# A change to a kernel

A Trainium2 kernel in Tile. Each change is traced through the code before it is run; then its result is given, and at the end why.

## The inputs

From the reference program:

~~~python
D_MODEL = 1024
BATCH = 1
SEQ = 2048
DEPTH = 2
N_A_LAYERS = DEPTH // 2
N_B_LAYERS = DEPTH - N_A_LAYERS
GLA_HEADS = 4
GLA_KEY_DIM = D_MODEL // 2
GLA_VAL_DIM = D_MODEL
GLA_HEAD_K = GLA_KEY_DIM // GLA_HEADS
GLA_HEAD_V = GLA_VAL_DIM // GLA_HEADS
GLA_GATE_RANK = 16
GLA_GATE_NORMALIZER = 16.0
GLA_CHUNK = 64
GLA_SPLITS = [GLA_KEY_DIM, 2 * GLA_KEY_DIM, 2 * GLA_KEY_DIM + GLA_VAL_DIM, 2 * GLA_KEY_DIM + 2 * GLA_VAL_DIM]
GLA_IN_DIM = 2 * GLA_KEY_DIM + 2 * GLA_VAL_DIM + GLA_GATE_RANK
SB_HEADS = 16
SB_HEAD_DIM = D_MODEL // SB_HEADS
SB_WIDTH = SB_HEADS * SB_HEAD_DIM
SB_QBLOCK = 128
RMS_EPS = 1e-6
kernel_name = 'yoco_gla_stickbreaking_adaln'
_first_inputs = setup_inputs
_narrow_inputs = setup_inputs
~~~

The reference program's inputs, by name, type and shape:

~~~text
x: float32 [1, 2048, 1024]
c: float32 [1, 1024]
norm_gain: float32 [2, 1024]
w_ada: float32 [2, 1024, 3072]
b_ada: float32 [2, 3072]
gla_w_in: float32 [1, 1024, 3088]
gla_w_gk2: float32 [1, 16, 512]
gla_b_gk: float32 [1, 512]
gla_o_gain: float32 [1, 256]
gla_w_out: float32 [1, 1024, 1024]
kv_gain: float32 [1024]
kv_w_ada: float32 [1024, 2048]
kv_b_ada: float32 [2048]
w_kv: float32 [1024, 2048]
sb_w_in: float32 [1, 1024, 2048]
sb_w_out: float32 [1, 1024, 1024]
final_gain: float32 [1024]
~~~

## The kernel

This version passes the check below.

~~~python
from contextlib import ExitStack
import numpy as np
import concourse.bass as bass
import concourse.tile as tile
from concourse import mybir
from concourse._compat import with_exitstack
F32 = mybir.dt.float32
F32R = mybir.dt.float32r
AF = mybir.ActivationFunctionType
ALU = mybir.AluOpType
PSUM = bass.MemoryType.PSUM
DRAM = bass.MemoryType.DRAM
P = 128
D = 1024
KT = D // P
SEQ = 2048
TG = 512
NG = SEQ // TG
GH = 4
GV = 256
SBP = 8
EPS = 1e-6
VECS = (("c", 8), ("b_ada", 48), ("norm_gain", 16), ("kv_b_ada", 16), ("kv_gain", 8),
        ("final_gain", 8), ("b_gk", 4), ("o_gain", 2))
GN = 16.0
QS = 128.0 ** -0.5
SCALE_B = 64.0 ** -0.5
@with_exitstack
def yoco_kernel(ctx: ExitStack, tc: tile.TileContext, I: dict, O: dict):
    nc = tc.nc
    cpool = ctx.enter_context(tc.tile_pool(name="cpool", bufs=1))
    act = ctx.enter_context(tc.tile_pool(name="act", bufs=12))
    wraw = ctx.enter_context(tc.tile_pool(name="wraw", bufs=3))
    wsp = ctx.enter_context(tc.tile_pool(name="wsp", bufs=10))
    m4 = ctx.enter_context(tc.tile_pool(name="m4", bufs=14))
    m2 = ctx.enter_context(tc.tile_pool(name="m2", bufs=22))
    pl = ctx.enter_context(tc.tile_pool(name="pl", bufs=4, space=PSUM))
    pz = ctx.enter_context(tc.tile_pool(name="pz", bufs=2, space=PSUM))
    pw = ctx.enter_context(tc.tile_pool(name="pw", bufs=2, space=PSUM))
    po = pl
    dram = ctx.enter_context(tc.tile_pool(name="dram", bufs=1, space=DRAM))
    def t2(name, dt=F32):
        return m2.tile([P, TG], dt, tag="m2", name=name)
    def t4(name, shape, dt=F32):
        return m4.tile(shape, dt, tag="m4", name=name)
    def tact(name):
        return act.tile([P, 2, TG], F32R, tag="act", name=name)
    def bank(pool, name):
        return pool.tile([P, 512], F32, tag=pool.name, name=name)
    ctx.enter_context(tc.manual_schedule(engines={mybir.EngineType.PE}))
    ident = cpool.tile([P, P], F32, tag="ident", name="ident")
    nc.gpsimd.memset(ident, 1.0)
    nc.gpsimd.affine_select(ident, ident, pattern=[[-1, P]], compare_op=ALU.is_equal,
                            fill=0.0, base=0, channel_multiplier=1)
    mean_d = cpool.tile([P, P], F32, tag="mean_d", name="mean_d")
    nc.vector.memset(mean_d, 1.0 / D)
    mean_v = cpool.tile([P, P], F32, tag="mean_v", name="mean_v")
    nc.vector.memset(mean_v, 1.0 / GV)
    ones = cpool.tile([P, 1], F32, tag="ones", name="ones")
    nc.vector.memset(ones, 1.0)
    epsc = cpool.tile([P, 1], F32, tag="epsc", name="epsc")
    nc.vector.memset(epsc, EPS)
    vecs = cpool.tile([P, sum(n for _, n in VECS)], F32, tag="vecs", name="vecs")
    nc.sync.dma_start(vecs, I["vecs"])
    off, V = 0, {}
    for name, n in VECS:
        V[name] = vecs[:, off:off + n]
        off += n
    c_col, b_ada, norm_gain = V["c"], V["b_ada"], V["norm_gain"]
    kv_b_ada, kv_gain, final_gain = V["kv_b_ada"], V["kv_gain"], V["final_gain"]
    b_gk, o_gain = V["b_gk"], V["o_gain"]
    s_col = cpool.tile([P, KT], F32, tag="s_col", name="s_col")
    nc.scalar.activation(s_col, c_col, AF.Sigmoid)
    nc.vector.tensor_tensor(s_col, s_col, c_col, op=ALU.mult)
    mods = {}
    def load_half(name, src, hf):
        raw = wraw.tile([P, 4, 256], F32, tag="wraw", name=f"wr_{name}_{hf}")
        nc.sync.dma_start(raw, src[:, 4 * hf:4 * hf + 4, :])
        hi = wsp.tile([P, 4, 256], F32R, tag="wsp", name=f"wh_{name}_{hf}")
        lo = wsp.tile([P, 4, 256], F32R, tag="wsp", name=f"wl_{name}_{hf}")
        return raw, hi, lo
    def load_split(name, src):
        out = []
        for hf in range(2):
            raw, hi, lo = load_half(name, src, hf)
            nc.scalar.activation(hi, raw, AF.Copy)
            nc.vector.tensor_tensor(lo, raw, hi.bitcast(F32), op=ALU.subtract)
            out += [(hi[:, j], lo[:, j]) for j in range(4)]
        return out
    def load_scaled(name, src, out, mod, acc):
        a, b = mod
        for hf in range(2):
            raw, hi, lo = load_half(name, src, hf)
            out += [(hi[:, j], lo[:, j]) for j in range(4)]
            for j in range(4):
                kt = 4 * hf + j
                s = a[:, kt:kt + 1]
                nc.scalar.activation(hi[:, j], raw[:, j], AF.Copy, scale=s)
                nc.vector.scalar_tensor_tensor(lo[:, j], raw[:, j], s, hi[:, j].bitcast(F32),
                                               op0=ALU.mult, op1=ALU.subtract)
                s = b[:, kt:kt + 1]
                if kt == 0:
                    nc.vector.tensor_scalar(acc, raw[:, j], s, None, op0=ALU.mult)
                else:
                    nc.vector.scalar_tensor_tensor(acc, raw[:, j], s, acc, op0=ALU.mult, op1=ALU.add)
                yield
    def mm3(out, w, blk, x, order=range(KT), first=True, last=True):
        end = len(order) - 1
        for i, kt in enumerate(order):
            hi, lo = w[kt]
            hi = hi[:, blk * P:(blk + 1) * P]
            lo = lo[:, blk * P:(blk + 1) * P]
            nc.tensor.matmul(out, hi, x[kt][0], start=first and i == 0, stop=False)
            nc.tensor.matmul(out, hi, x[kt][1], start=False, stop=False)
            nc.tensor.matmul(out, lo, x[kt][0], start=False, stop=last and i == end)
            yield
    def urgent():
        return tc.high_priority(offset=1000)
    def result(gen):
        while True:
            try:
                next(gen)
            except StopIteration as e:
                return e.value
    def run(gen):
        for _ in gen:
            pass
    def chain(*gens):
        for x in gens:
            yield from x
    def weave(main, *sides):
        for i, _ in enumerate(main):
            for gen, start, every in sides:
                if i >= start and (i - start) % every == 0:
                    next(gen, None)
    def sumsq_steps(name, xs):
        acc = t2(f"ss_{name}")
        for i, x in enumerate(xs):
            if i == 0:
                nc.scalar.activation(acc, x, AF.Square)
            else:
                s = t2(f"sq_{name}_{i}")
                nc.scalar.activation(s, x, AF.Square)
                nc.vector.tensor_tensor(acc, acc, s, op=ALU.add)
            yield
        return acc
    def rstd(name, sq, mean):
        ms = bank(po, f"ms_{name}")
        sq = sq if isinstance(sq, list) else [sq]
        for i, x in enumerate(sq):
            nc.tensor.matmul(ms, mean, x, start=i == 0, stop=i == len(sq) - 1)
        r = t2(f"r_{name}")
        q = t2(f"rq_{name}")
        nc.scalar.activation(r, ms, AF.Ln, bias=epsc)
        nc.scalar.activation(r, r, AF.Exp, scale=-0.5)
        nc.scalar.activation(q, r, AF.Square)
        nc.vector.scalar_tensor_tensor(q, ms, epsc, q, op0=ALU.add, op1=ALU.mult)
        nc.vector.tensor_scalar(q, q, -0.5, 1.5, op0=ALU.mult, op1=ALU.add)
        nc.vector.tensor_tensor(r, r, q, op=ALU.mult)
        return r
    def split(hi, lo, src):
        nc.scalar.activation(hi, src, AF.Copy)
        nc.vector.tensor_tensor(lo, src, hi.bitcast(F32), op=ALU.subtract)
        return hi, lo
    def ada_rows(name, w, j, pool):
        acc = t4(f"aa_{name}_{j}", [P, D])
        for kt in range(KT):
            raw = pool.tile([P, D], F32, tag=pool.name, name=f"wa_{name}_{j}_{kt}")
            nc.sync.dma_start(raw, w[kt * P:(kt + 1) * P, j * D:(j + 1) * D])
            s = s_col[:, kt:kt + 1]
            if kt == 0:
                nc.vector.tensor_scalar(acc, raw, s, None, op0=ALU.mult)
            else:
                nc.vector.scalar_tensor_tensor(acc, raw, s, acc, op0=ALU.mult, op1=ALU.add)
            yield
        return acc
    def ada_sum(pc, acc):
        for f in range(8):
            nc.tensor.matmul(pc[:, f:f + 1], acc[:, f * P:(f + 1) * P], ones, start=True, stop=True)
    def new_cond(name, n):
        mods[name] = cpool.tile([P, 8 * n], F32, tag=f"cond_{name}", name=f"cond_{name}")
        return mods[name]
    def ada(name, w, b, j0, n):
        cond = new_cond(name, n)
        for j in range(n):
            acc = yield from ada_rows(name, w, j0 + j, wraw)
            for _ in range(3):
                yield
            pc = bank(po, f"pc_{name}_{j}")
            ada_sum(pc, acc)
            nc.vector.tensor_tensor(cond[:, 8 * j:8 * j + 8], pc[:, 0:8],
                                    b[:, 8 * (j0 + j):8 * (j0 + j) + 8], op=ALU.add)
            yield
    def modulation(name, gain, cond):
        a = cpool.tile([P, KT], F32, tag=f"a_{name}", name=f"a_{name}")
        nc.vector.scalar_tensor_tensor(a, cond[:, 8:16], 1.0, gain, op0=ALU.add, op1=ALU.mult)
        return a, cond[:, 0:8]
    x1_d = [dram.tile([P, KT, TG], F32, tag=f"x1_{g}", name=f"x1_{g}") for g in range(NG)]
    xn_d = [dram.tile([P, KT, 2, TG], F32, tag=f"xn_{g}", name=f"xn_{g}") for g in range(NG)]
    og_d = [dram.tile([P, SBP, TG], F32, tag=f"og_{g}", name=f"og_{g}") for g in range(NG)]
    def load_x(g, i, name="x"):
        t = t4(f"{name}_{g}_{i}", [P, 2, TG])
        nc.sync.dma_start(t, I["x"][g][:, 2 * i:2 * i + 2, :])
        return [t[:, 0], t[:, 1]]
    def normed_in(T):
        r = rstd(f"x{T.g}", T.ss, mean_d)
        yield
        yield
        for i in range(4):
            xs = load_x(T.g, i, "xx")
            for j in range(2):
                modulate(T, 2 * i + j, xs[j], r)
                yield
    def modulate(T, kt, src, r):
        a, b = mods["l0m"]
        a, b = a[:, kt:kt + 1], b[:, kt:kt + 1]
        name = f"h_{T.g}_{kt}"
        h = tact(name) if kt < 4 else t4(name, [P, 2, TG], F32R)
        xn = t2(f"xn_{T.g}_{kt}")
        if r is not None:
            nc.vector.tensor_tensor(xn, src, r, op=ALU.mult)
            src = xn
        if r is None and kt % 2:
            nc.vector.tensor_scalar(xn, src, a, b, op0=ALU.mult, op1=ALU.add)
        else:
            nc.scalar.activation(xn, src, AF.Identity, bias=b, scale=a)
        T.hs.append(split(h[:, 0], h[:, 1], xn))
    def start():
        T = start_group(0)
        xs = sum((load_x(0, i) for i in range(4)), [])
        sq = []
        for kt in range(KT):
            sq.append(t2(f"sq_x0_{kt}"))
            nc.scalar.activation(sq[kt], xs[kt], AF.Square)
        r = rstd("x0", sq, mean_d)
        for kt in range(KT):
            eng = nc.gpsimd if kt % 2 else nc.vector
            eng.tensor_tensor(xs[kt], xs[kt], r, op=ALU.mult)
        w = I["w_ada"][0]
        accs = [None, None]
        accs[0] = yield from ada_rows("l0", w, 0, act)
        cond = new_cond("l0", 2)
        pc = bank(po, "pc_l0")
        rows = ada_rows("l0", w, 1, act)
        for _ in range(4):
            next(rows)
        ada_sum(pc[:, 0:8], accs[0])
        accs[1] = yield from rows
        ada_sum(pc[:, 8:16], accs[1])
        with urgent():
            nc.vector.tensor_tensor(cond, pc[:, 0:16], b_ada[:, 0:16], op=ALU.add)
            mods["l0m"] = modulation("l0", norm_gain[:, 0:8], cond)
        gate_weights()
        ahead.append(next(blocks))
        for kt in range(KT):
            modulate(T, kt, xs[kt], None)
        return T
    masks = cpool.tile([P, 2, TG], mybir.dt.bfloat16, tag="masks", name="masks")
    nc.gpsimd.memset(masks, 1.0)
    nc.gpsimd.memset(masks[:, 0].rearrange("p (c t) -> p c t", t=64)[:, :, 0:1], 0.0)
    nc.gpsimd.memset(masks[:, 1].rearrange("p (c t) -> p c t", t=128)[:, :, 0:1], 0.0)
    states = [t4(f"state{i}", [P, GH, GV]) for i in range(2)]
    nc.gpsimd.memset(states[0], 0.0)
    lrw = cpool.tile([P, KT, 32], F32R, tag="lrw", name="lrw")
    gk2 = cpool.tile([32, 512], F32, tag="gk2", name="gk2")
    def gate_weights():
        raw = m2.tile([P, KT, 16], F32, tag="m2", name="lrw_raw")
        nc.sync.dma_start(raw, I["w_lr"])
        nc.scalar.activation(lrw[:, :, 0:16], raw, AF.Copy)
        nc.vector.tensor_tensor(lrw[:, :, 16:32], raw, lrw[:, :, 0:16].bitcast(F32), op=ALU.subtract)
        nc.sync.dma_start(gk2[0:16], I["w_gk2"])
        nc.sync.dma_start(gk2[16:32], I["w_gk2"])
    def gate_low_rank(T):
        pr = bank(po, f"plr_{T.g}")
        for kt in range(KT):
            nc.tensor.matmul(pr[0:32], lrw[:, kt], T.hs[kt][0], start=kt == 0, stop=False)
            nc.tensor.matmul(pr[0:32], lrw[:, kt], T.hs[kt][1], start=False, stop=kt == KT - 1)
        T.lr = t2(f"lr_{T.g}")
        with urgent():
            nc.vector.tensor_copy(T.lr[0:32], pr[0:32])
    def gate(T, h):
        n = f"{T.g}_{h}"
        u = bank(po, f"u_{n}")
        nc.tensor.matmul(u, gk2[:, h * P:(h + 1) * P], T.lr[0:32], start=True, stop=True)
        bg = b_gk[:, h:h + 1]
        gk = t2(f"gk_{n}")
        e = t2(f"e_{n}")
        nc.vector.tensor_scalar(gk, u, bg, 0.0, op0=ALU.add, op1=ALU.min)
        nc.scalar.activation(e, u, AF.Abs, bias=bg)
        nc.scalar.activation(e, e, AF.Exp, scale=-1.0)
        nc.scalar.activation(e, e, AF.Ln, bias=1.0)
        nc.vector.tensor_tensor(gk, gk, e, op=ALU.subtract)
        b64 = e
        b128 = t2(f"b128_{n}")
        b64c = b64.rearrange("p (c t) -> p c t", t=64)
        b128c = b128.rearrange("p (c t) -> p c t", t=128)
        nc.vector.tensor_tensor_scan(b64, masks[:, 0], gk, 0.0, ALU.mult, ALU.add)
        nc.vector.tensor_tensor_scan(b128, masks[:, 1], gk, 0.0, ALU.mult, ALU.add)
        bl = m2.tile([P, 8], F32, tag="bl", name=f"bl_{n}", bufs=2)
        nc.vector.tensor_scalar(bl[:, 0:4], b128c[:, :, 127], 1.0 / GN, None, op0=ALU.mult)
        nc.vector.tensor_scalar(bl[:, 4:8], b64c[:, 0::2, 63], 1.0 / GN, None, op0=ALU.mult)
        G = Piece()
        G.ke, G.kf, G.kn, G.qe, G.qf = gk, t2(f"kf_{n}"), t2(f"kn_{n}"), b64, b128
        nc.scalar.activation(G.ke, b64, AF.Exp, scale=-1.0 / GN)
        for s in range(4):
            nc.scalar.activation(G.kf[:, s * P:(s + 1) * P], b128[:, s * P:(s + 1) * P], AF.Exp,
                                 bias=bl[:, s:s + 1], scale=-1.0 / GN)
            nc.scalar.activation(G.kn[:, s * 64:(s + 1) * 64], b64c[:, 2 * s, :], AF.Exp,
                                 bias=bl[:, 4 + s:5 + s], scale=-1.0 / GN)
        nc.scalar.activation(G.qe, b64, AF.Exp, scale=1.0 / GN)
        nc.scalar.activation(G.qf, b128, AF.Exp, scale=1.0 / GN)
        G.dec = m2.tile([P, 4], F32, tag="dec", name=f"dec_{n}", bufs=3)
        nc.scalar.activation(G.dec, bl[:, 0:4], AF.Exp)
        T.G[h] = G
    def qkv(T, h):
        n = f"{T.g}_{h}"
        wv = next_weight()
        v = t4(f"v_{n}", [P, 4, GV])
        for half in range(2):
            pv = bank(pl, f"pv_{n}_{half}")
            for s in range(2):
                tb = 2 * half + s
                o = pv[:, s * GV:(s + 1) * GV]
                for kt in range(KT):
                    hi, lo = wv[kt]
                    xh = T.hs[kt][0][:, tb * P:(tb + 1) * P]
                    xl = T.hs[kt][1][:, tb * P:(tb + 1) * P]
                    nc.tensor.matmul(o, xh, hi, start=kt == 0, stop=False)
                    nc.tensor.matmul(o, xh, lo, start=False, stop=False)
                    nc.tensor.matmul(o, xl, hi, start=False, stop=kt == KT - 1)
                    if kt % 2:
                        yield
            with urgent():
                nc.scalar.activation(v[:, 2 * half:2 * half + 2], pv, AF.Copy)
        wkq = next_weight()
        G = T.G[h]
        G.v = v
        pk = bank(pl, f"pk_{n}")
        yield from mm3(pk, wkq, 0, T.hs)
        with urgent():
            nc.vector.tensor_tensor(G.ke, pk, G.ke, op=ALU.mult)
            kn = G.kn[:, 0:256].rearrange("p (c t) -> p c t", t=64)
            nc.vector.tensor_tensor(kn, pk.rearrange("p (c t) -> p c t", t=64)[:, 0::2, :], kn, op=ALU.mult)
            nc.vector.tensor_tensor(G.kf, pk, G.kf, op=ALU.mult)
        pq = bank(pl, f"pq_{n}")
        yield from mm3(pq, wkq, 1, T.hs)
        with urgent():
            nc.vector.scalar_tensor_tensor(G.qe, pq, QS, G.qe, op0=ALU.mult, op1=ALU.mult)
            nc.vector.scalar_tensor_tensor(G.qf, pq, QS, G.qf, op0=ALU.mult, op1=ALU.mult)
    def gla(T, h):
        n = f"{T.g}_{h}"
        G = T.G.pop(h)
        psc = bank(pw, f"psc_{n}")
        for s in range(4):
            c0 = s * P
            nc.tensor.matmul(psc[:, c0:c0 + P], G.ke[:, c0:c0 + P], G.qe[:, c0:c0 + P], start=True, stop=True)
            nc.tensor.matmul(psc[0:64, c0 + 64:c0 + P], G.kn[:, s * 64:(s + 1) * 64],
                             G.qe[:, c0 + 64:c0 + P], start=True, stop=True)
            yield
        sc = t2(f"sc_{n}")
        with urgent():
            nc.scalar.activation(sc, psc, AF.Copy)
        sc3 = sc.rearrange("p (c t) -> p c t", t=P)
        nc.gpsimd.affine_select(sc3, sc3, pattern=[[0, 4], [1, P]], compare_op=ALU.is_ge,
                                fill=0.0, base=0, channel_multiplier=-1)
        pkt = bank(pw, f"pkt_{n}")
        for s in range(4):
            nc.tensor.transpose(pkt[:, s * P:(s + 1) * P], G.kf[:, s * P:(s + 1) * P], ident)
        kft = t2(f"kft_{n}")
        with urgent():
            nc.vector.tensor_copy(kft, pkt)
        for _ in range(T.gap):
            yield
        pos = [bank(pz, f"po_{n}_{v2}") for v2 in range(2)]
        old, new = states[T.g % 2][:, h], states[(T.g + 1) % 2][:, h]
        part = t4(f"st_{n}", [P, 3, GV])
        st = [old] + [part[:, i] for i in range(3)] + [new]
        for s in range(4):
            cols = slice(s * P, (s + 1) * P)
            for v2 in range(2):
                nc.tensor.matmul(pos[v2][:, cols], G.v[:, s, v2 * P:(v2 + 1) * P], sc[:, cols],
                                 start=s == 0, stop=False)
            if s % 2 == 0:
                pst = bank(pw, f"pst_{n}_{s}")
            inc = pst[:, (s % 2) * GV:(s % 2 + 1) * GV]
            nc.tensor.matmul(inc, kft[:, cols], G.v[:, s], start=True, stop=True)
            with urgent():
                nc.vector.scalar_tensor_tensor(st[s + 1], st[s], G.dec[:, s:s + 1], inc,
                                               op0=ALU.mult, op1=ALU.add)
            yield
        for _ in range(T.gap - 2):
            yield
        for s in range(4):
            cols = slice(s * P, (s + 1) * P)
            for v2 in range(2):
                nc.tensor.matmul(pos[v2][:, cols], st[s][:, v2 * P:(v2 + 1) * P], G.qf[:, cols],
                                 start=False, stop=s == 3)
            yield
        with urgent():
            ss = result(sumsq_steps(f"o{n}", pos))
        for _ in range(T.gap - 2):
            yield
        r = rstd(f"o{n}", ss, mean_v)
        on = t4(f"on_{n}", [P, 2, TG])
        for v2 in range(2):
            nc.vector.scalar_tensor_tensor(on[:, v2], pos[v2], o_gain[:, v2:v2 + 1], r,
                                           op0=ALU.mult, op1=ALU.mult)
        T.on[h] = on
        yield
    def out_gate(T, h):
        n = f"{T.g}_{h}"
        wg = next_weight()
        for v2 in range(2):
            pg = bank(pl, f"pg_{n}_{v2}")
            yield from mm3(pg, wg, v2, T.hs)
            sg = t2(f"sg_{n}_{v2}")
            nc.scalar.activation(sg, pg, AF.Sigmoid)
            nc.vector.tensor_tensor(sg, pg, sg, op=ALU.mult)
            T.sg[h, v2] = sg
    def gated(T, h):
        on = T.on.pop(h)
        for v2 in range(2):
            sg = T.sg.pop((h, v2))
            nc.vector.tensor_tensor(sg, on[:, v2], sg, op=ALU.mult)
            og = tact(f"og_{T.g}_{h}_{v2}")
            T.og.append(split(og[:, 0], og[:, 1], sg))
    def out_proj(T):
        g = T.g
        gt = mods["g0"]
        T.x1 = []
        for fp in range(4):
            w = next_weight()
            x1 = t4(f"x1_{g}_{fp}", [P, 2, TG])
            nc.sync.dma_start(x1, I["x"][g][:, 2 * fp:2 * fp + 2, :])
            py = [bank(pl, f"py_{g}_{2 * fp + j}") for j in range(2)]
            for hf in range(2) if fp == 0 else ():
                for j in range(2):
                    yield from mm3(py[j], w, j, T.og, range(4 * hf, 4 * hf + 4), hf == 0, hf == 1)
            for j in range(2):
                f = 2 * fp + j
                if fp:
                    yield from mm3(py[j], w, j, T.og)
                nc.vector.scalar_tensor_tensor(x1[:, j], py[j], gt[:, f:f + 1], x1[:, j],
                                               op0=ALU.mult, op1=ALU.add)
                T.x1.append(x1[:, j])
            nc.sync.dma_start(x1_d[g][:, 2 * fp:2 * fp + 2, :], x1)
    def normed_out(T):
        g = T.g
        ss = yield from sumsq_steps(f"y{g}", T.x1)
        for _ in range(10):
            yield
        r = rstd(f"y{g}", ss, mean_d)
        for f in range(KT):
            nc.vector.tensor_tensor(T.x1[f], T.x1[f], r, op=ALU.mult)
            xn = tact(f"x1n_{g}_{f}")
            split(xn[:, 0], xn[:, 1], T.x1[f])
            nc.sync.dma_start(xn_d[g][:, f], xn.bitcast(F32))
            yield
    class Piece:
        pass
    def start_group(g):
        T = Piece()
        T.g, T.hs, T.G, T.on, T.sg, T.og = g, [], {}, {}, {}, []
        T.gap = 8
        return T
    def squares_in(T):
        T.ss = yield from sumsq_steps(f"x{T.g}", (x for i in range(4) for x in load_x(T.g, i)))
    def call(f, *a):
        f(*a)
        yield
    def weight_blocks():
        for g in range(NG):
            seq = [("v", 0), ("kq", 0), ("v", 1), ("kq", 1), ("v", 2), ("kq", 2), ("g", 0),
                   ("v", 3), ("kq", 3), ("g", 1), ("g", 2), ("g", 3)] + [("out0", i) for i in range(4)]
            for kind, i in seq:
                yield load_split(f"{kind}{g}_{i}", I["w_" + kind][i])
    blocks = weight_blocks()
    ahead = []
    def next_weight():
        if not ahead:
            ahead.append(next(blocks))
        w = ahead.pop()
        n = next(blocks, None)
        if n is not None:
            ahead.append(n)
        return w
    sides = []
    def spawn(gen, delay=0, every=1):
        sides.append([gen, delay, every])
        return gen
    def play(main):
        for _ in main:
            for f in list(sides):
                if f[1] > 0:
                    f[1] -= 1
                else:
                    f[1] = f[2] - 1
                    try:
                        next(f[0])
                    except StopIteration:
                        sides.remove(f)
    def heads(T):
        for h in range(GH):
            while T.ready <= h:
                yield
            yield from gla(T, h)
    def gates(T):
        for h in range(GH):
            while h not in T.on or (h, 1) not in T.sg:
                yield
            gated(T, h)
            yield
    def is_ready(T):
        T.ready += 1
        yield
    def layer0():
        T = result(start())
        after = iter(())
        slow = ada("g0", I["w_ada"][0], b_ada, 2, 1)
        for g in range(NG):
            gate_low_rank(T)
            T.ready = 0
            spawn(slow, 3, 8)
            spawn(call(gate, T, 0), 1)
            spawn(after, 6, 2)
            mix, gat = spawn(heads(T)), spawn(gates(T))
            N = start_group(g + 1) if g + 1 < NG else None
            for h, g_h in ((0, ()), (1, ()), (2, (0,)), (3, (1, 2, 3))):
                if h + 1 < GH:
                    spawn(call(gate, T, h + 1), 20)
                yield from qkv(T, h)
                spawn(is_ready(T), 5)
                for i in g_h:
                    if i == 2 and N:
                        spawn(squares_in(N), 2, 2)
                    yield from out_gate(T, i)
            run(mix)
            run(gat)
            into = normed_in(N) if N else prepare_pair(0)
            spawn(into, 4, 5 if N else 4)
            yield from out_proj(T)
            run(into)
            run(slow)
            after = normed_out(T)
            if g == 0:
                slow = ada("kv", I["kv_w_ada"], kv_b_ada, 0, 2)
            if g == 1:
                mods["kvm"] = modulation("kv", kv_gain, mods["kv"])
                slow = ada("l1", I["w_ada"][1], b_ada[:, 24:48], 0, 3)
            if g == 2:
                mods["l1m"] = modulation("l1", norm_gain[:, 8:16], mods["l1"])
                mods["g1"] = mods["l1"][:, 16:24]
            T = N
        last.append(after)
    A, B = slice(0, 64), slice(64, 128)
    def new_weights(p):
        W = Piece()
        W.acc = t2(f"wacc_{p}").rearrange("p (i f) -> p i f", i=2)
        W.w, W.bias = {}, [None, None]
        return W
    def pair_weights(p, W, i):
        which, m = (("w_kv", "kvm"), ("w_qg", "l1m"))[i]
        W.w[which] = []
        return load_scaled(f"{which}{p}", I[which][p], W.w[which], mods[m], W.acc[:, i])
    def pair_bias(p, W, i):
        if W.bias[i] is None:
            pb = bank(pl, f"pb_{p}_{i}")
            W.bias[i] = m2.tile([P, 2], F32, tag="wbias", name=f"wbias_{p}_{i}", bufs=4)
            for j in range(2):
                nc.tensor.matmul(pb[:, j:j + 1], W.acc[:, i, j * P:(j + 1) * P], ones,
                                 start=True, stop=True)
            nc.vector.tensor_copy(W.bias[i], pb[:, 0:2])
        return W.bias[i][:, 0:1], W.bias[i][:, 1:2]
    LIN_STEPS = 4 * KT + 1
    def pair_linear(p, g, W, Ls):
        L = Piece()
        prev = Ls[g - 1] if g else None
        Ls.append(L)
        xs = []
        for kt in range(KT):
            x = tact(f"xb_{p}_{g}_{kt}")
            nc.sync.dma_start(x.bitcast(F32), xn_d[g][:, kt])
            xs.append((x[:, 0], x[:, 1]))
        n = f"{p}_{g}"
        pv = bank(pl, f"lv_{n}")
        yield from mm3(pv, W.w["w_kv"], 1, xs)
        bk, bv = pair_bias(p, W, 0)
        vt = t2(f"vt_{n}")
        nc.scalar.activation(vt, pv, AF.Identity, bias=bv)
        L.last = m2.tile([P, 1], F32, tag="vlast", name=f"vl_{n}", bufs=2)
        nc.gpsimd.tensor_copy(L.last, vt[:, TG - 1:TG])
        dv = t2(f"dv_{n}")
        nc.vector.tensor_tensor(dv[:, 1:], vt[:, 1:], vt[:, 0:TG - 1], op=ALU.subtract)
        if prev is None:
            nc.gpsimd.tensor_copy(dv[:, 0:1], vt[:, 0:1])
        else:
            nc.gpsimd.tensor_tensor(dv[:, 0:1], vt[:, 0:1], prev.last, op=ALU.subtract)
        pk = bank(pl, f"lk_{n}")
        yield from mm3(pk, W.w["w_kv"], 0, xs)
        L.k = t4(f"k_{n}", [P, 2, TG], F32R)
        nc.scalar.activation(L.k[A, 0], pk[A], AF.Identity, bias=bk[A])
        nc.scalar.activation(L.k[B, 1], pk[B], AF.Identity, bias=bk[B])
        nc.vector.scalar_tensor_tensor(L.k[B, 0], pk[A], bk[A], L.k[A, 0].bitcast(F32),
                                       op0=ALU.add, op1=ALU.subtract)
        nc.vector.scalar_tensor_tensor(L.k[A, 1], pk[B], bk[B], L.k[B, 1].bitcast(F32),
                                       op0=ALU.add, op1=ALU.subtract)
        pq = bank(pl, f"lq_{n}")
        yield from mm3(pq, W.w["w_qg"], 0, xs)
        bq, bgt = pair_bias(p, W, 1)
        L.q = t4(f"q_{n}", [P, 2, TG], F32R)
        L.ql = t2(f"ql_{n}", F32R)
        nc.scalar.activation(L.q[A, 0], pq[A], AF.Identity, bias=bq[A])
        nc.scalar.activation(L.q[B, 1], pq[B], AF.Identity, bias=bq[B])
        nc.gpsimd.dma_start(L.q[B, 0].bitcast(F32), L.q[A, 0].bitcast(F32))
        nc.gpsimd.dma_start(L.q[A, 1].bitcast(F32), L.q[B, 1].bitcast(F32))
        nc.vector.scalar_tensor_tensor(L.ql[A], pq[A], bq[A], L.q[A, 0].bitcast(F32),
                                       op0=ALU.add, op1=ALU.subtract)
        nc.vector.scalar_tensor_tensor(L.ql[B], pq[B], bq[B], L.q[B, 1].bitcast(F32),
                                       op0=ALU.add, op1=ALU.subtract)
        pg = bank(pl, f"lg_{n}")
        for i, _ in enumerate(mm3(pg, W.w["w_qg"], 1, xs)):
            yield
            if i == 5:
                pd = bank(pl, f"pd_{n}")
                for s in range(4):
                    nc.tensor.transpose(pd[:, s * P:(s + 1) * P], dv[:, s * P:(s + 1) * P], ident)
                L.v = t4(f"v2_{n}", [P, 4, 2, 2, 64], F32R)
                pd4 = pd.rearrange("p (s h d) -> p s h d", s=4, h=2)
                nc.scalar.activation(L.v[:, :, :, 0], pd4, AF.Copy)
                nc.vector.tensor_tensor(L.v[:, :, :, 1], pd4, L.v[:, :, :, 0].bitcast(F32), op=ALU.subtract)
        L.g = t2(f"g_{n}")
        nc.scalar.activation(L.g, pg, AF.Sigmoid, bias=bgt)
        nc.vector.scalar_tensor_tensor(L.g, pg, bgt, L.g, op0=ALU.add, op1=ALU.mult)
    class Unit:
        def __init__(self, p, g, h, c, Ls, before):
            self.p, self.g, self.h, self.c = p, g, h, c
            self.Ls, self.before = Ls, before
            self.diag = c == g
            self.n = f"{p}_{g}_{h}_{c}"
            self.S, self.split = [], []
        def scores(self, tb):
            L, h, diag = self.Ls[self.g], self.h, self.diag
            k = self.Ls[self.c].k
            mine = slice(64 * h, 64 * h + 64)
            w = (tb + 1) * P if diag else TG
            tcol = slice(tb * P, (tb + 1) * P)
            z = bank(pz, f"z_{self.n}_{tb}")[:, 0:w]
            nc.tensor.matmul(z, L.q[:, h, tcol], k[:, h, 0:w], start=True, stop=False)
            nc.tensor.matmul(z, L.ql[mine, tcol], k[mine, h, 0:w], start=False, stop=True)
            s_ = t2(f"S_{self.n}_{tb}")
            s = s_[:, 0:w]
            nc.scalar.activation(s, z, AF.Sigmoid, scale=SCALE_B)
            nc.scalar.activation(z, z, AF.Sigmoid, scale=-SCALE_B)
            if diag:
                nc.gpsimd.affine_select(s[:, w - P:], s[:, w - P:], pattern=[[-1, P]],
                                        compare_op=ALU.is_gt, fill=0.0, base=0, channel_multiplier=1)
            nc.vector.tensor_tensor_scan(s[:, ::-1], z[:, ::-1], s[:, ::-1],
                                         0.0 if diag else self.before.S[tb][:, 0:1], ALU.mult, ALU.add)
            self.S.append(s_)
        def turn(self, sb):
            t0 = sb if self.diag else 0
            pt = bank(pw, f"pt_{self.n}_{sb}")
            for tb in range(t0, 4):
                nc.tensor.transpose(pt[:, tb * P:(tb + 1) * P], self.S[tb][:, sb * P:(sb + 1) * P], ident)
            hi = t2(f"sh_{self.n}_{sb}", F32R)[:, t0 * P:]
            lo = t2(f"sl_{self.n}_{sb}", F32R)[:, t0 * P:]
            nc.scalar.activation(hi, pt[:, t0 * P:], AF.Copy)
            nc.vector.tensor_tensor(lo, pt[:, t0 * P:], hi.bitcast(F32), op=ALU.subtract)
            self.split.append((hi, lo))
        def values(self, sb):
            if self.diag and sb == 0:
                self.o = bank(po, f"o_{self.n}")
            elif sb == 0:
                self.o = self.before.o
            t0 = sb if self.diag else 0
            o = self.o[:, t0 * P:]
            v = self.Ls[self.c].v[:, sb, self.h].rearrange("p a d -> p (a d)")
            hi, lo = self.split[sb]
            nc.tensor.matmul(o, v, hi, start=self.diag and sb == 0, stop=False)
            nc.tensor.matmul(o, v, lo, start=False, stop=self.c == 0 and sb == 3)
            if self.c == 0 and sb == 3:
                self.finish()
        def finish(self):
            p, g, h = self.p, self.g, self.h
            L = self.Ls[g]
            mine = slice(64 * h, 64 * h + 64)
            other = slice(64 - 64 * h, 128 - 64 * h)
            if h == 0:
                L.o = t2(f"oB_{p}_{g}")
            tmp = t2(f"ot_{p}_{g}_{h}")
            nc.scalar.activation(tmp[mine], self.o[other], AF.Copy)
            nc.vector.tensor_tensor(L.o[mine], self.o[mine], tmp[mine], op=ALU.add)
            if h == 1:
                nc.vector.tensor_tensor(L.o, L.o, L.g, op=ALU.mult)
                if p < SBP - 1:
                    nc.sync.dma_start(og_d[g][:, p], L.o)
                else:
                    last_ogs[g][p] = split(t2(f"ogh_{g}", F32R), t2(f"ogl_{g}", F32R), L.o)
    FINAL_STEPS = 9 * KT + 11 + SBP - 1
    last_ogs = {g: {} for g in range(NG)}
    def final_inputs(g):
        for i in range(SBP - 1):
            og = tact(f"ogs_{g}_{i}")
            raw = og[:, 1].bitcast(F32)
            nc.sync.dma_start(raw, og_d[g][:, i, :])
            last_ogs[g][i] = split(og[:, 0], og[:, 1], raw)
            yield
    def final(g):
        gt = mods["g1"]
        ogs = last_ogs[g]
        x2s = []
        ahead = [load_split(f"f{g}_0", I["w_out1"][0])]
        for fp in range(4):
            w = ahead.pop()
            if fp < 3:
                ahead.append(load_split(f"f{g}_{fp + 1}", I["w_out1"][fp + 1]))
            x2 = t4(f"x2_{g}_{fp}", [P, 2, TG])
            nc.sync.dma_start(x2, x1_d[g][:, 2 * fp:2 * fp + 2, :])
            pys = [bank(pl, f"pf_{g}_{2 * fp + j}") for j in range(2)]
            for hf in range(2):
                for j in range(2):
                    yield from mm3(pys[j], w, j, ogs, range(4 * hf, 4 * hf + 4), hf == 0, hf == 1)
            for j in range(2):
                f = 2 * fp + j
                nc.vector.scalar_tensor_tensor(x2[:, j], pys[j], gt[:, f:f + 1], x2[:, j],
                                               op0=ALU.mult, op1=ALU.add)
                x2s.append(x2[:, j])
        ss = yield from sumsq_steps(f"f{g}", x2s)
        for _ in range(10 if g < NG - 1 else 0):
            yield
        r = rstd(f"f{g}", ss, mean_d)
        for f in range(KT):
            nc.vector.scalar_tensor_tensor(x2s[f], x2s[f], final_gain[:, f:f + 1], r,
                                           op0=ALU.mult, op1=ALU.mult)
            nc.sync.dma_start(O["y"][g][:, f, :], x2s[f])
    LAG_T, LAG_V = 4 + 1, 1
    Ws = {}
    def prepare_pair(p):
        Ws[p] = new_weights(p)
        for i in range(2):
            yield from pair_weights(p, Ws[p], i)
    def layer1(after):
        Ls = {p: [] for p in range(SBP)}
        weave(pair_linear(0, 0, Ws[0], Ls[0]), (after, 2, 4))
        turns, values = [], []
        final_all = chain(*[f(g) for g in range(NG - 1) for f in (final_inputs, final)])
        def step(gens, at):
            for f in gens:
                gen, n, f0, f1 = f[:4]
                want = min(n, int(n * (at - f0) / (f1 - f0) + 1e-6))
                while f[4] < want:
                    next(gen, None)
                    f[4] += 1
        for p in range(SBP):
            for g in range(NG):
                units = []
                for h in range(2):
                    before = None
                    for c in range(g, -1, -1):
                        before = Unit(p, g, h, c, Ls[p], before)
                        units.append(before)
                fill = [[after, 26, 0, 1, 0]] if p == 0 and g < 2 else []
                if p == SBP - 1 and g:
                    if g == 1:
                        fill.append([chain(*[pair_linear(p, i, Ws[p], Ls[p]) for i in (2, 3)]),
                                     2 * LIN_STEPS, 0, 1, 0])
                    else:
                        at = (LAG_T + LAG_V + 2) / (4 * len(units))
                        fill.append([final_all, FINAL_STEPS * (1.3 if g == 2 else 1.7), at, 1, 0])
                elif g + 1 < NG:
                    fill.append([pair_linear(p, g + 1, Ws[p], Ls[p]), LIN_STEPS, 0, 1, 0])
                elif p + 1 < SBP:
                    fill.append([pair_weights(p + 1, Ws[p + 1], 1), KT, 0, 0.4, 0])
                    fill.append([pair_linear(p + 1, 0, Ws[p + 1], Ls[p + 1]), LIN_STEPS, 0, 1, 0])
                if g == 2 and p + 1 < SBP:
                    Ws[p + 1] = new_weights(p + 1)
                    fill.append([pair_weights(p + 1, Ws[p + 1], 0), KT, 0.5, 1, 0])
                steps = [(u, j) for u in units for j in range(4)]
                for i, (u, j) in enumerate(steps):
                    u.scores(j)
                    turns.append((u, j))
                    step(fill, (i + 0.5) / len(steps))
                    if len(values) > LAG_V:
                        v = values.pop(0)
                        v[0].values(v[1])
                    step(fill, (i + 1) / len(steps))
                    if len(turns) > LAG_T:
                        t = turns.pop(0)
                        t[0].turn(t[1])
                        values.append(t)
                for f in fill:
                    if f[0] is not final_all and (f[0] is not after or g):
                        run(f[0])
        while turns or values:
            if turns:
                t = turns.pop(0)
                t[0].turn(t[1])
                values.append(t)
            if len(values) > (LAG_V if turns else 0):
                v = values.pop(0)
                v[0].values(v[1])
        run(final_all)
        run(chain(final_inputs(NG - 1), final(NG - 1)))
    last = []
    play(layer0())
    layer1(last[0])
def _col(a):
    a = np.asarray(a).reshape(-1)
    return np.ascontiguousarray(a.reshape(-1, P).T)
def _blocks(w, n):
    w = np.asarray(w)
    return np.ascontiguousarray(w.reshape(KT, P, w.shape[1] // n, n).transpose(2, 1, 0, 3))
def _pair(a, b, n=P):
    return np.ascontiguousarray(np.concatenate([_blocks(a, n), _blocks(b, n)], axis=3))
def layout(inp):
    inp = {k: np.asarray(v) for k, v in inp.items()}
    wi = inp["gla_w_in"][0]
    kd = 512
    return {
        "x": np.ascontiguousarray(inp["x"][0].reshape(NG, TG, KT, P).transpose(0, 3, 2, 1)),
        "vecs": np.concatenate([_col(inp[{"b_gk": "gla_b_gk", "o_gain": "gla_o_gain"}.get(name, name)])
                                for name, _ in VECS], axis=1),
        "w_ada": inp["w_ada"],
        "kv_w_ada": inp["kv_w_ada"],
        "w_kq": _pair(wi[:, kd:2 * kd], wi[:, 0:kd]),
        "w_v": _blocks(wi[:, 2 * kd:2 * kd + D], 256),
        "w_g": _blocks(wi[:, 2 * kd + D:2 * kd + 2 * D], 256),
        "w_lr": _blocks(wi[:, 2 * kd + 2 * D:], 16)[0],
        "w_gk2": inp["gla_w_gk2"][0],
        "w_out0": _blocks(inp["gla_w_out"][0], 256),
        "w_kv": _pair(inp["w_kv"][:, :D], inp["w_kv"][:, D:]),
        "w_qg": _pair(inp["sb_w_in"][0][:, :D], inp["sb_w_in"][0][:, D:]),
        "w_out1": _blocks(inp["sb_w_out"][0], 256),
    }
def kernel(**inputs):
    import concourse.bacc as _bacc
    from concourse.bass_utils import run_bass_kernel_spmd as _run
    nc = _bacc.Bacc("TRN2", target_bir_lowering=False, num_devices=1)
    arrays, I = {}, {}
    for name, a in layout(inputs).items():
        arrays[f"in_{name}_dram"] = a = np.ascontiguousarray(a)
        I[name] = nc.dram_tensor(f"in_{name}_dram", a.shape, mybir.dt.from_np(a.dtype), kind="ExternalInput").ap()
    O = {"y": nc.dram_tensor("out_y_dram", (NG, P, KT, TG), F32, kind="ExternalOutput").ap()}
    with tile.TileContext(nc) as tc:
        yoco_kernel(tc, I, O)
    r = _run(nc, [arrays], core_ids=[0])
    y = r.results[0]["out_y_dram"]
    return np.ascontiguousarray(y.transpose(0, 3, 2, 1).reshape(1, SEQ, D))
~~~

## The check

Each version is built for the chip and then run in the instruction-level simulator with its race detector on. The run must end, and the outputs must be finite and agree with the reference within bounds. A version can fail by a data race, a semaphore race, a deadlock, NaN or inf, wrong values, a read of memory that it has not written, or a refusal by the build. The simulator fills memory that was never written with NaN and refuses most reads of bytes that still belong to an earlier tile. Tile gives a tile its slot at its first write; tiles of one tag take their slots in the order in which the code first writes them, while other ready work may be reordered; a deadlock over slots is found when the kernel is built.

## Change 1, to the kernel above

~~~diff
--- before.py
+++ after.py
@@ -32,8 +32,8 @@
     act = ctx.enter_context(tc.tile_pool(name="act", bufs=12))
     wraw = ctx.enter_context(tc.tile_pool(name="wraw", bufs=3))
     wsp = ctx.enter_context(tc.tile_pool(name="wsp", bufs=10))
-    m4 = ctx.enter_context(tc.tile_pool(name="m4", bufs=14))
-    m2 = ctx.enter_context(tc.tile_pool(name="m2", bufs=22))
+    m4 = ctx.enter_context(tc.tile_pool(name="m4", bufs=15))
+    m2 = ctx.enter_context(tc.tile_pool(name="m2", bufs=21))
     pl = ctx.enter_context(tc.tile_pool(name="pl", bufs=4, space=PSUM))
     pz = ctx.enter_context(tc.tile_pool(name="pz", bufs=2, space=PSUM))
     pw = ctx.enter_context(tc.tile_pool(name="pw", bufs=2, space=PSUM))
@@ -608,15 +608,16 @@
         yield from mm3(pq, W.w["w_qg"], 0, xs)
         bq, bgt = pair_bias(p, W, 1)
         L.q = t4(f"q_{n}", [P, 2, TG], F32R)
-        L.ql = t2(f"ql_{n}", F32R)
+        L.ql = t4(f"ql_{n}", [P, 2, TG], F32R)
         nc.scalar.activation(L.q[A, 0], pq[A], AF.Identity, bias=bq[A])
         nc.scalar.activation(L.q[B, 1], pq[B], AF.Identity, bias=bq[B])
-        nc.gpsimd.dma_start(L.q[B, 0].bitcast(F32), L.q[A, 0].bitcast(F32))
-        nc.gpsimd.dma_start(L.q[A, 1].bitcast(F32), L.q[B, 1].bitcast(F32))
-        nc.vector.scalar_tensor_tensor(L.ql[A], pq[A], bq[A], L.q[A, 0].bitcast(F32),
+        nc.vector.scalar_tensor_tensor(L.ql[A, 0], pq[A], bq[A], L.q[A, 0].bitcast(F32),
                                        op0=ALU.add, op1=ALU.subtract)
-        nc.vector.scalar_tensor_tensor(L.ql[B], pq[B], bq[B], L.q[B, 1].bitcast(F32),
+        nc.vector.scalar_tensor_tensor(L.ql[B, 1], pq[B], bq[B], L.q[B, 1].bitcast(F32),
                                        op0=ALU.add, op1=ALU.subtract)
+        for x in L.q, L.ql:
+            nc.gpsimd.dma_start(x[B, 0].bitcast(F32), x[A, 0].bitcast(F32))
+            nc.gpsimd.dma_start(x[A, 1].bitcast(F32), x[B, 1].bitcast(F32))
         pg = bank(pl, f"lg_{n}")
         for i, _ in enumerate(mm3(pg, W.w["w_qg"], 1, xs)):
             yield
@@ -641,12 +642,11 @@
         def scores(self, tb):
             L, h, diag = self.Ls[self.g], self.h, self.diag
             k = self.Ls[self.c].k
-            mine = slice(64 * h, 64 * h + 64)
             w = (tb + 1) * P if diag else TG
             tcol = slice(tb * P, (tb + 1) * P)
             z = bank(pz, f"z_{self.n}_{tb}")[:, 0:w]
             nc.tensor.matmul(z, L.q[:, h, tcol], k[:, h, 0:w], start=True, stop=False)
-            nc.tensor.matmul(z, L.ql[mine, tcol], k[mine, h, 0:w], start=False, stop=True)
+            nc.tensor.matmul(z, L.ql[:, h, tcol], k[:, h, 0:w], start=False, stop=True)
             s_ = t2(f"S_{self.n}_{tb}")
             s = s_[:, 0:w]
             nc.scalar.activation(s, z, AF.Sigmoid, scale=SCALE_B)
~~~

### Trace

1. Hunks, in order.
 - Pools: `m4` goes from `bufs=14` to `bufs=15`, and `m2` from `bufs=22` to `bufs=21`. Both are SBUF pools.
 - `pair_linear`: `L.ql` moves from tag `m2` (`[P, TG]`) to tag `m4` (`[P, 2, TG]`, F32R). The two subtractions now write `L.ql[A, 0]` and `L.ql[B, 1]`. The two Pool-queue copies of `L.q` move after them, and two matching copies of `L.ql` are added.
 - `scores`: `mine` is deleted. The second matmul reads `L.ql[:, h, tcol]` and `k[:, h, 0:w]` on 128 partitions. It targets the same `pz` bank.

2. Values of `k`. For h=0, `L.k[A, 0]` holds the high part of head 0, and `L.k[B, 0]` holds `pk[A] + bk[A] - L.k[A, 0]`, its low part. For h=1, `L.k[B, 1]` is the high part and `L.k[A, 1]` the low part. Each `k[:, h]` is thus high and low stacked along the contraction.

3. Values of the new second matmul. For h=0, `L.ql[A, 0]` is the low part of q and `L.ql[B, 0]` is its copy, so the sum is q_lo·k_hi + q_lo·k_lo. The old one gave only q_lo·k_hi. The first matmul gives q_hi·(k_hi + k_lo). The full product now results, which is slightly more exact. For h=1, `x[A, 1]` is copied from `x[B, 1]` and the same holds.

4. Is any byte of `L.ql` unwritten? [A,0] and [B,1] come from VectorE, [B,0] and [A,1] from the loop's DMAs. All four quarters are covered before `scores`, which is issued after `pair_linear` finishes. Tile tracks the accesses of a `pool.tile`, so the matmul waits for the DMAs. The same tracking orders each DMA after its producer. Nothing is missing.

5. Operand rules. The subtraction reads `pq[A]` from PSUM, the scalar `bq[A]` and `L.q[A, 0]` from SBUF, all starting at partition 0; the other starts at 64. There is one PSUM tensor input in each. The output starts in the same quadrant. The DMA is SBUF to SBUF, 64 partitions, 512 contiguous floats, with F32 on both sides through `bitcast`, so it does not cast. Dim 0 alone selects partitions. The matmul has K=128, M=128, N=w≤512: one bank. Both matmuls of the group now cover the same array rows and the same output. These are legal.

6. PSUM accumulation. The first has `start=True`, the second `start=False`, on identical `z`. The bits set by the first make the second add. Closed.

7. Space. Is the net growth harmless? One `m4` slot is 4 × 1024 = 4096 bytes; one `m2` slot is 4 × 512 = 2048. The change adds 4096 and removes 2048, a net of +2048 bytes per partition. The pools are large, so the total is added in bytes, with each small tile padded to 32 bytes.
 - `cpool`: ident 512, mean_d 512, mean_v 512, ones 32, epsc 32, vecs 110 × 4 = 440 padded to 448, s_col 32. Sum 2080.
 - `cpool` conditions: cond_l0 64, cond_g0 32, cond_kv 64, cond_l1 96, and a_l0, a_kv, a_l1 at 32 each. Sum 352.
 - `cpool` rest: masks 2 × 512 × 2 = 2048, lrw 8 × 32 × 4 = 1024, gk2 512 × 4 = 2048. Sum 5120. All `cpool`: 7552.
 - `act`: 12 × 4096 = 49152.
 - `wraw`: 3 × 4096 = 12288.
 - `wsp`: 10 × 4096 = 40960.
 - `m4`: 15 × 4096 = 61440 (was 57344).
 - `m2` tag `m2`: 21 × 2048 = 43008 (was 45056).
 - `m2` other tags: bl 2 × 32, dec 3 × 32, wbias 4 × 32, vlast 2 × 32, sum 352.
 After the change: 7552 + 49152 + 12288 + 40960 + 61440 + 43008 + 352 = 214752.
 Before the change: 212704.

8. The limit. The Trainium skill's SBUF page gives 224 KiB active per partition on trn2, less 16 KiB for the DMA-descriptor scratch: 229376 − 16384 = 212992 bytes. The passing version lies 288 bytes under that, so it agrees with the limit. The changed version lies 1760 bytes above it.

9. Could the total be overcounted by 1760 bytes? Every pool is entered on `ctx` and stays open to the end, so none can reuse another's bytes. The largest tile of tag `m4` is really 4096 bytes: `t4(f"q_{n}", [P, 2, TG], F32R)` and `v` as `[P, 4, GV]`. Tag `m2` holds `[P, TG]` in four bytes, 2048. `gk2` has only 32 partitions, but the allocator reserves its bytes on all 128. Padding over the raw sizes amounts to a few hundred bytes at most. Even with no padding at all the excess stays above 1 KiB. The overrun stands.

10. Slots, for completeness. In layer 1, `m4` gains one long-lived tile per group (`L.ql` beside `L.k`, `L.q`, `L.v`) and tag `m2` loses one. Within one pair four groups hold k and v until the last group's units end. At g=3 that is 8 tiles, plus q and ql for the current group, plus q, ql, k and v of the next pair's first group: 14 of 15. In the last pair all of k and v are 8, q and ql of groups 2 and 3 are 4, leaving 3 for the `x2` tiles of `final`, which needs 4 live at once. Group 2's q and ql are released during g=3, as the in-order units of group 2 end, so more slots come free. Tag `m2` swaps one slot for one tile that is no longer there; during a transition two `ql` tiles leave it. No certain cycle is shown.

11. Weighing. The arithmetic, coverage, partitions and ordering of the new `ql` hold. The pool hunk does not pay for its slot: a 4 KiB slot is bought with a 2 KiB one, when only 288 bytes were free. This overrun does not depend on any schedule and is met when addresses are given out, before any simulation. The remaining doubt is whether the builder's usable size is exactly 212992 bytes. The forecast is a refusal by the build for lack of SBUF space.

Verdict before the run: the build refuses it (chance of passing: 7 in 100).

### Result

The version was refused by the build.

~~~text
ValueError: Not enough space for pool "m2" with 42.34375 kb per partition, max_allocated=0 in MemoryType.SB. There was 40.46875 kb per partition left
  Pool allocated at kernel.py:36
  line 845, in kernel: yoco_kernel(tc, I, O)
~~~

## Trying a fix

Steps 7 to 9 found this overrun. Pool `m2` asks 42.34375 kb, or 43360 bytes (21 × 2048 + 352), where 40.46875 kb, or 41440, remain after `m4`'s fifteenth slot: 1920 bytes short. `masks` and `gk2`, used only in layer 0, can leave `cpool` for reusable slots.

~~~diff
--- before.py
+++ after.py
@@ -34,5 +34,5 @@
     wsp = ctx.enter_context(tc.tile_pool(name="wsp", bufs=10))
     m4 = ctx.enter_context(tc.tile_pool(name="m4", bufs=15))
-    m2 = ctx.enter_context(tc.tile_pool(name="m2", bufs=21))
+    m2 = ctx.enter_context(tc.tile_pool(name="m2", bufs=22))
     pl = ctx.enter_context(tc.tile_pool(name="pl", bufs=4, space=PSUM))
     pz = ctx.enter_context(tc.tile_pool(name="pz", bufs=2, space=PSUM))
@@ -256,5 +256,5 @@
             modulate(T, kt, xs[kt], None)
         return T
-    masks = cpool.tile([P, 2, TG], mybir.dt.bfloat16, tag="masks", name="masks")
+    masks = t4("masks", [P, 2, TG])
     nc.gpsimd.memset(masks, 1.0)
     nc.gpsimd.memset(masks[:, 0].rearrange("p (c t) -> p c t", t=64)[:, :, 0:1], 0.0)
@@ -263,5 +263,5 @@
     nc.gpsimd.memset(states[0], 0.0)
     lrw = cpool.tile([P, KT, 32], F32R, tag="lrw", name="lrw")
-    gk2 = cpool.tile([32, 512], F32, tag="gk2", name="gk2")
+    gk2 = m2.tile([32, 512], F32, tag="m2", name="gk2")
     def gate_weights():
         raw = m2.tile([P, KT, 16], F32, tag="m2", name="lrw_raw")
@@ -715,6 +715,11 @@
             if fp < 3:
                 ahead.append(load_split(f"f{g}_{fp + 1}", I["w_out1"][fp + 1]))
-            x2 = t4(f"x2_{g}_{fp}", [P, 2, TG])
-            nc.sync.dma_start(x2, x1_d[g][:, 2 * fp:2 * fp + 2, :])
+            if fp < 3:
+                xt = t4(f"x2_{g}_{fp}", [P, 2, TG])
+                x2 = [xt[:, 0], xt[:, 1]]
+            else:
+                x2 = [t2(f"x2_{g}_{fp}_{j}") for j in range(2)]
+            for j in range(2):
+                nc.sync.dma_start(x2[j], x1_d[g][:, 2 * fp + j, :])
             pys = [bank(pl, f"pf_{g}_{2 * fp + j}") for j in range(2)]
             for hf in range(2):
@@ -723,7 +728,7 @@
             for j in range(2):
                 f = 2 * fp + j
-                nc.vector.scalar_tensor_tensor(x2[:, j], pys[j], gt[:, f:f + 1], x2[:, j],
+                nc.vector.scalar_tensor_tensor(x2[j], pys[j], gt[:, f:f + 1], x2[j],
                                                op0=ALU.mult, op1=ALU.add)
-                x2s.append(x2[:, j])
+                x2s.append(x2[j])
         ss = yield from sumsq_steps(f"f{g}", x2s)
         for _ in range(10 if g < NG - 1 else 0):
~~~

Moving both tiles frees 4096 bytes. With `m2` at 22 it asks 45408 of 45536, leaving 128. The overrun hid a slot cycle: in the last pair at g=2, eight k and v tiles, four q and ql tiles and four `x2` tiles need 16 `m4` slots. The last `x2` now takes two `m2` slots, those `ql` left, so 15 suffice. The remaining risk is layer 0, where `gk2` leaves 21 `m2` slots instead of 22; its estimated need is below that. Chance of passing: 77 in 100.

The patched version passed the check.

The run confirms that the space and the slots suffice in the simulator (the patched version was not run on a chip). The patch cures the fault for the check and keeps the new `L.ql` whole. It gives up one `m2` slot to `gk2` and one `m4` slot to `masks` until the last `gate` call of layer 0 is done with them. No run tested the split of the last `x2` alone, so the need for 16 `m4` slots is an estimate, and the slot cycle that the try says the overrun hid is read from the code and was not reported by any run.

## Why change 1 failed

The rule that decides the case is the one the message states: a pool must fit in what the earlier pools leave. One more `m4` slot costs twice what one `m2` slot gives back, so the change has a net cost of 2048 bytes per partition. The passing kernel was protected only by its counts of 14 and 22, which left 128 bytes spare.

On a chip. The build refuses this version, so no program exists and nothing reaches a chip.

The trace in hindsight. The forecast was right, and for the right cause. Steps 7 and 8 decided it: net growth of 2048 bytes, set against almost no free space. The message confirms step 7's 43008 + 352.

Step 8 is false in "288 bytes under that" and "1760 bytes above it": the message gives 128 and 1920. Step 11 repeats "only 288 bytes were free"; it was 128. The gap of 160 bytes lies outside `m2`, and the printed lines do not show where.

The doubt in step 11 about the usable size is settled as far as the shortage goes. Step 10 is false in "Group 2's q and ql are released during g=3": their last readers are the `scores` calls of group 2, all issued before g=3. It also missed that `final(0)` runs to its end within g=2, so its `rstd` matmul, which needs the fourth `x2`, comes on TensorE before the last of those calls. Its question, whether 15 and 21 slots suffice with the tiles as the change had them, was settled by no run: the patched version has 15 and 22 and places `masks`, `gk2` and the last `x2` elsewhere.

To carry over. When a change trades slots between pools with tiles of different size, multiply each change in `bufs` by the bytes of the largest tile of each tag that takes that pool's `bufs`, and compare the net with the spare bytes of the passing kernel.
